# A change to a kernel

A Trainium2 kernel in Tile for eight cores. Each change is traced through the code before it is run; then its result is given, and at the end why.

## The inputs

From the reference program:

~~~python
D_MODEL = 1024
BATCH = 1
SEQ = 256
DEPTH = 2
CHUNK = 64
MIX_WIDTH = D_MODEL
N_MIXERS = 4
GROUP_WIDTH = MIX_WIDTH // N_MIXERS
POOL_WINDOWS = (2, 4, 8, 16)
POOL_GROUP = GROUP_WIDTH // len(POOL_WINDOWS)
SGU_HEADS = 4
SGU_BLOCK = 128
SGU_HEAD_DIM = GROUP_WIDTH // SGU_HEADS
LRU_BLOCKS = 4
LRU_BLOCK_DIM = GROUP_WIDTH // LRU_BLOCKS
CONV_WIDTH = 4
LRU_C = 8.0
HGRN_HEADS = 4
HGRN_HEAD_DIM = GROUP_WIDTH // HGRN_HEADS
N_IN_SLICES = 9
IN_WIDTH = N_IN_SLICES * GROUP_WIDTH
D_FF = 7 * D_MODEL // 2
N_EXPERTS = 8
TOP_K = 2
N_DENSE = (DEPTH + 1) // 2
N_MOE = DEPTH // 2
EPS = 1e-6
MIN_FORGET = 1e-30
kernel_name = 'hybrid_stream_block'
~~~

The reference program's inputs, by name, type and shape, before any split over the cores:

~~~text
x: bfloat16 [1, 256, 1024]
c: bfloat16 [1, 1024]
w_mod: bfloat16 [2, 1024, 6144]
b_mod: bfloat16 [2, 6144]
norm_mix: bfloat16 [2, 1024]
norm_ffn: bfloat16 [2, 1024]
norm_final: bfloat16 [1024]
w_in: bfloat16 [2, 1024, 2304]
w_out: bfloat16 [2, 1024, 1024]
pool_w: bfloat16 [2, 4, 64, 64]
pool_scale: bfloat16 [2, 256]
pool_out_norm: bfloat16 [2, 256]
sgu_ws: bfloat16 [2, 4, 128, 128]
sgu_b: bfloat16 [2, 4, 128]
sgu_out_norm: bfloat16 [2, 256]
conv_w: bfloat16 [2, 4, 256]
conv_b: bfloat16 [2, 256]
lru_wa: bfloat16 [2, 4, 64, 64]
lru_ba: bfloat16 [2, 256]
lru_wx: bfloat16 [2, 4, 64, 64]
lru_bx: bfloat16 [2, 256]
lru_lambda: bfloat16 [2, 256]
lru_out_norm: bfloat16 [2, 256]
hgrn_gamma: bfloat16 [2, 256]
hgrn_out_norm: bfloat16 [2, 256]
ffn_w1: bfloat16 [1, 1024, 3584]
ffn_w3: bfloat16 [1, 1024, 3584]
ffn_w2: bfloat16 [1, 3584, 1024]
router_w: bfloat16 [1, 1024, 8]
router_b: bfloat16 [1, 8]
moe_w1: bfloat16 [1, 8, 1024, 3584]
moe_w3: bfloat16 [1, 8, 1024, 3584]
moe_w2: bfloat16 [1, 8, 3584, 1024]
~~~

## The kernel

This version passes the check below. Parts that the changes do not touch are left out, as marked.

~~~python
import numpy as np
import ml_dtypes
import concourse.bass as bass
import concourse.tile as tile
from concourse import mybir
from concourse.dve_ops import TENSOR_MUL_SAT
BF = mybir.dt.bfloat16
F32 = mybir.dt.float32
AF = mybir.ActivationFunctionType
OP = mybir.AluOpType
G8 = [list(range(8))]
H4 = ("core_a", "core_b")
A8 = ("core_a", "core_b", "hbm")
EPS = 1e-6
def input_shard_spec():
    return {
        "w_mod": (None, None, A8),
        "b_mod": (None, A8),
        "w_out": (None, None, A8),
        "pool_w": (None, H4, None, None),
        "pool_scale": (None, H4),
        "sgu_ws": (None, H4, None, None),
# ... lines 23 to 38 left out
def _tables():
# ... lines 40 to 52 left out
    for L in (1, 2, 4, 8):
        lv.append((s // (2 * L) == t // (2 * L)) & (s % (2 * L) < L) & (t % (2 * L) >= L))
    for i, m in enumerate(lv):
        m6[:, i, :] = np.tile(m.astype(np.float32), (4, 1))
# ... lines 57 to 69 left out
    iot = np.tile(np.arange(1, 257, dtype=np.float32)[None, :], (128, 1))
# ... lines 71 to 74 left out
def kernel(tc, ins, outs):
    nc = tc.nc
    V, S, PE, GP, SP = nc.vector, nc.scalar, nc.tensor, nc.gpsimd, nc.sync
    ET = mybir.EngineType
    out = outs[0]
    cnp, pnp = _tables()
    ctab = nc.inline_tensor(cnp, name="ctab")
    ptab = nc.inline_tensor(pnp, name="ptab")
    NB = 14
    I32 = mybir.dt.int32
    with tc.sbuf_pool(name="cst", bufs=1) as cst, tc.sbuf_pool(name="wk", bufs=1) as wk, \
            tc.sbuf_pool(name="wt", bufs=1) as wp, tc.psum_pool(name="ps", bufs=8) as pp, \
            tc.manual_schedule(engines={ET.Activation, ET.PE, ET.DVE, ET.Pool}):
        def ps():
            return pp.tile([128, 512], F32, name="ps", tag="ps")
        def psb():
            return pp.tile([128, 1024], BF, name="psb", tag="ps")
        def t_(name, shape, dt=F32, pool=wk, **kw):
            return pool.tile(shape, dt, name=name, tag=kw.pop("tag", name), **kw)
        def c_(name, shape, dt=BF):
            return cst.tile(shape, dt, name=name, tag=name)
        gate = [None]
        def ld(out_, in_):
            d = SP.dma_start(out=out_, in_=in_)
            if gate[0] is not None:
                tc.add_manual_dep(d.ins, gate[0].ins.name,
                                  mybir.DependencyInfo(mybir.DependencyClass.Sync, mybir.DependencyReason.DATA),
                                  reason="pace the weight loads")
            return d
        def wtile(name, shape):
            return wp.tile(shape, BF, name=name, tag="mw", bufs=NB)
        def load_mod(l, mid=None):
            v = ins["w_mod"][l].rearrange("(k p) n -> p k n", p=128)
            w = [wtile(f"wm{l}{q}", [128, 8, 384]) for q in range(2)]
            for q in range(2):
                ld(w[q][:], v[:, :, q * 384:(q + 1) * 384])
                if mid is not None and q == 0:
                    mid()
            return w
# ... lines 114 to 117 left out
        GP.dma_start(out=c8[:], in_=ins["c"][0].rearrange("(k p) -> k p", p=128))
        con = c_("con", [128, cnp.shape[1]])
        S.dma_start(out=con[:, 0:128], in_=ctab[:, 0:128])
        vrow, prow = c_("vrow", [52, 128]), c_("prow", [34, 128])
        GP.memset(prow[:], 0.0)
        def vrows():
            SP.dma_start(out=vrow[0:12, :], in_=ins["b_mod"][:, :].rearrange("l (m p) -> (l m) p", p=128))
            SP.dma_start(out=vrow[12:28, :], in_=ins["norm_mix"][:, :].rearrange("l (k p) -> (l k) p", p=128))
            SP.dma_start(out=vrow[28:44, :], in_=ins["norm_ffn"][:, :].rearrange("l (k p) -> (l k) p", p=128))
            SP.dma_start(out=vrow[44:52, :], in_=ins["norm_final"][:].rearrange("(k p) -> k p", p=128))
        wm0 = load_mod(0, lambda: vrows())
# ... lines 129 to 141 left out
        FS = (5, 6, 3, 8, 4, 1)
        def load_wf(l, wf=None, parts=range(6)):
            wf = wf or wtile(f"wf{l}", [128, 8, 384])
            v = ins["w_in"][l].rearrange("(k p) n -> p k n", p=128)
            for i in parts:
                ld(wf[:, :, i * 64:(i + 1) * 64], v[:, :, bass.ds(FS[i] * 256 + sp_h * 64, 64)])
            return wf
        def load_wtk(l):
            wtk = wtile(f"wtk{l}", [128, 8, 384])
            v = ins["w_in"][l].rearrange("(k p) n -> p k n", p=128)
            ld(wtk[:, :, 0:256], v[:, :, 512:768])
            ld(wtk[:, :, 256:320], v[:, :, bass.ds(sp_h * 64, 64)])
            ld(wtk[:, :, 320:384], v[:, :, bass.ds(7 * 256 + sp_h * 64, 64)])
            return wtk
        def load_wout(l):
            w = t_("wo", [128, 8, 128], BF)
            v = ins["w_out"][l].rearrange("(m h q) n -> m q h n", m=4, q=64)
            for m in range(4):
                ld(w[(m % 2) * 64:(m % 2) * 64 + 64, m // 2::2, :], v[m])
            return w
        wf0 = load_wf(0, None, range(0, 3))
        SP.dma_start(out=prow[16:24, 0:64], in_=ins["conv_w"][:, :, :].rearrange("l k c -> (l k) c"))
        SP.dma_start(out=prow[26:28, 0:64], in_=ins["lru_ba"][:, :])
        SP.dma_start(out=prow[26:28, 64:128], in_=ins["lru_bx"][:, :])
        SP.dma_start(out=prow[28:30, 0:64], in_=ins["lru_lambda"][:, :])
        SP.dma_start(out=prow[30:32, 0:64], in_=ins["pool_scale"][:, :])
        for hf in range(2):
            SP.dma_start(out=prow[24:26, hf * 64:hf * 64 + 64], in_=ins["conv_b"][:, :])
            SP.dma_start(out=prow[32:34, hf * 64:hf * 64 + 64], in_=ins["hgrn_gamma"][:, :])
        for m, nme in enumerate(("pool_out_norm", "sgu_out_norm", "lru_out_norm", "hgrn_out_norm")):
            GP.dma_start(out=prow[(m // 2) * 8:(m // 2) * 8 + 8, (m % 2) * 64:(m % 2) * 64 + 64], in_=ins[nme][:, :].rearrange("l (h q) -> (l h) q", q=64))
        wtk0 = wtile("wtk0", [128, 8, 384])
        win = [(wf0, wtk0), None]
        def small(eng, tl, src):
            eng.dma_start(out=tl, in_=src)
        wax, ws = c_("wax", [64, 2, 128]), c_("ws", [128, 2, 128])
        small(GP, wax[:, :, 0:64], ins["lru_wa"][:, 0].rearrange("l i j -> i l j"))
        small(GP, wax[:, :, 64:128], ins["lru_wx"][:, 0].rearrange("l i j -> i l j"))
        small(GP, ws[:], ins["sgu_ws"][:, 0].rearrange("l t s -> t l s"))
        pw, sgb = c_("pw", [64, 2, 64]), c_("sgb", [1, 2, 128])
        gain, pm = c_("gain", [128, 2, 8]), c_("pm", [128, 2, 256])
        rw, rb = c_("rw", [128, 8, 8]), c_("rb", [1, 8])
        wo = [None, None]
        def later_loads():
            v = ins["w_in"][0].rearrange("(k p) n -> p k n", p=128)
            load_wf(0, wf0, range(3, 6))
            ld(con[:, 128:], ctab[:, 128:])
            ld(wtk0[:, :, 0:256], v[:, :, 512:768])
            ld(wtk0[:, :, 256:320], v[:, :, bass.ds(sp_h * 64, 64)])
            ld(wtk0[:, :, 320:384], v[:, :, bass.ds(7 * 256 + sp_h * 64, 64)])
            ld(pm[:], ptab[bass.ds(sp_h, 1)].rearrange("o p b t -> p (o b) t"))
            ld(pw[:], ins["pool_w"][:, 0].rearrange("l i j -> i l j"))
            ld(sgb[:], ins["sgu_b"][:, 0:1].rearrange("l o t -> o l t"))
        ones, ones64, RS1, xpad = c_("ones", [128, 128]), c_("ones64", [128, 64]), c_("RS1", [128, 256]), c_("xpad", [64, 259])
        zt = c_("zt", [128, 128])
        V.memset(ones[:], 1.0)
        V.memset(ones64[:], 1.0 / 64)
# ... lines 199 to 206 left out
        V.tensor_copy(id32[:], ident)
        def warm(n):
            p_ = ps()
            for _ in range(n):
                PE.matmul(p_[:], wz[:, 0:128], wz[:], start=True, stop=True)
        def rsq(dst, src, tmp):
            S.activation(tmp, src, AF.Ln, bias=EPS)
            S.activation(dst, tmp, AF.Exp, scale=-0.5)
        def sil2(dst, th, x):
            V.scalar_tensor_tensor(dst, th, 1.0, x, OP.add, OP.mult)
# ... lines 217 to 225 left out
        ssx = c_("ssx", [128, 2], F32)
        for b in range(2):
            junk = wk.tile([128, 1024], BF, name="junk", tag="sq")
# ... lines 229 to 231 left out
        cth = c_("cth", [128, 8], F32)
        S.activation(cth[:], cps[:, 0:8], AF.Tanh, scale=0.5)
        cact = c_("cact", [128, 8])
        sil2(cact[:], cth[:], cps[:, 0:8])
        S.preload_act_table_set("natural_log_exp_and_others")
        def collective(dst, src, **kw):
            with tc.collective(replica_groups=G8, shared_outs=[dst], sems=1) as cc:
                (r,) = cc.sems
                n = cc.remote_dma_broadcast_einops(dst, src, remote_sem=r, **kw)
                cc.wait_inc(r, n, acquire=[dst])
        def reduce_own(part, tag, meanwhile=None):
            got = t_("got" + tag, [128, 8, 256], BF, tag=tag)
            collective(got[:], part[:], rearrange="R p S t -> S p R t")
            if meanwhile is not None:
                meanwhile()
            p_ = ps()
            for r in range(8):
                PE.matmul(p_[:, 0:256], ident, got[:, r, :], start=(r == 0), stop=(r == 7))
            return p_
        mo_gate = []
        def do_mod(l, w):
            mp = ps()
            for m in range(6):
                for k in range(8):
                    PE.matmul(mp[:, m:m + 1], w[m // 3][:, k, (m % 3) * 128:(m % 3) * 128 + 128], cact[:, k:k + 1], start=(k == 0), stop=(k == 7))
            mo = c_(f"mo{l}", [128, 6], F32)
            mg = V.scalar_tensor_tensor(mo[:], mp[:, 0:6], 0.5, bmod[:, l, :], OP.mult, OP.add)
            mc = c_(f"mc{l}", [128, 8, 6], F32)
            mo_gate.append(mg)
            collective(mc[:], mo[:], repeat="R p m -> S p R m")
            return mc
        def mod_cols(l, mc):
            mcf = mc[:].rearrange("p r m -> p (r m)")
            gc = c_(f"gc{l}", [128, 2, 8], F32)
            V.scalar_tensor_tensor(gc[:, 0, :], mcf[:, 8:16], 1.0, nmix[:, l, :], OP.add, OP.mult)
            shb = c_(f"shb{l}", [128, 2, 8])
            V.tensor_copy(shb[:, 0, :], mcf[:, 0:8])
            i_ = V.tensor_copy(shb[:, 1, :], mcf[:, 24:32])
            V.scalar_tensor_tensor(gc[:, 1, :], mcf[:, 32:40], 1.0, nffn[:, l, :], OP.add, OP.mult)
            go = c_(f"go{l}", [128, 2], F32)
            V.tensor_copy(go[:, 0:1], mcf[:, bass.ds(v_pid + 16, 1)])
            V.tensor_copy(go[:, 1:2], mcf[:, bass.ds(v_pid + 40, 1)])
            return mcf, gc, shb, go, i_
        xown = c_("xown", [128, 256], F32)
        V.tensor_copy(xown[:], xall[:, bass.ds(v_pid, 1), 0:256].rearrange("p o t -> p (o t)"))
# ... lines 277 to 286 left out
        lbt, hc = c_("lbt", [128, 1], F32), c_("hc", [128, 4], F32)
        def derive_params():
            p_ = psb()
            PE.transpose(p_[:, 0:34], prow[:], ident[0:34, 0:34])
            V.tensor_copy(pcf[:], p_[:, 0:34])
            V.tensor_copy(gain[:].rearrange("p l (h a) -> p a l h", a=2), p_[:, 0:16].rearrange("p (a l h) -> p a l h", a=2, l=2))
            V.tensor_scalar(baxh[:], pcf[:, 26:28], 0.5, None, OP.mult)
        def derive_taps(l):
            for k in range(4):
                GP.tensor_scalar(cdg[:, l, k, :].rearrange("p (a c) -> p a c", a=2), ident[0:64, 0:64].unsqueeze(1).to_broadcast([64, 2, 64]), cvwf[:, l, k:k + 1], None, OP.mult)
        def derive_ws():
            for l in range(2):
                p_ = psb()
                PE.transpose(p_[:, 0:128], ws[:, l, :], ident)
                V.tensor_mul(wsT[:, l, :], p_[:, 0:128], tri)
        def derive_tanh():
            V.tensor_sub(lbt[:], gam[:, 1:2], gam[:, 0:1])
            S.activation(lbt[:], lbt[:], AF.Tanh, scale=0.5)
            V.tensor_scalar(hc[:, 0:1], lbt[:], -0.25, 0.25, OP.mult, OP.add)
            V.tensor_scalar(hc[:, 1:2], lbt[:], 0.25, 0.75, OP.mult, OP.add)
            V.tensor_scalar(hc[:, 2:3], lbt[:], 0.125, -0.125, OP.mult, OP.add)
            V.tensor_scalar(hc[:, 3:4], lbt[:], -0.125, 0.125, OP.mult, OP.add)
        def derive_log():
            V.scalar_tensor_tensor(la[:], lam, -1.0, lam, OP.mult, OP.min)
            S.activation(la[:], la[:], AF.Exp)
            S.activation(la[:], la[:], AF.Ln, bias=1.0)
            V.tensor_scalar(lamf[:], lam, 0.0, None, OP.min)
            V.tensor_sub(c2[:], lamf[:], la[:])
            V.tensor_scalar(c2[:], c2[:], 4.0, None, OP.mult)
            V.tensor_scalar(c16[:], c2[:], 2.0, None, OP.mult)
        def norm(ss):
            ln = wk.tile([128, 2], F32, name="nln", tag="nln", bufs=2)
            rs = wk.tile([128, 2], F32, name="nrs", tag="nrs", bufs=2)
            si = wk.tile([128, 2], BF, name="nsi", tag="nsi", bufs=2)
            S.activation(ln[:], ss, AF.Ln, scale=1.0 / 1024, bias=EPS)
            S.activation(rs[:], ln[:], AF.Exp, scale=-0.5)
            S.activation(si[:], ln[:], AF.Exp, scale=0.5)
            return rs, si
        def token_ss(xa):
            ss = wk.tile([128, 2], F32, name="nss", tag="nss", bufs=2)
            i_ = V.tensor_reduce(ss[:], xa[:, :, 256:260].bitcast(F32).rearrange("p r b -> p b r"), mybir.AxisListType.X, OP.add)
            return ss[:]
        def split_r(rs):
            rh = wk.tile([128, 2, 2], BF, name="nrh", tag="nrh", bufs=2)
            V.tensor_copy(rh[:, 0, :], rs[:])
            V.tensor_sub(rh[:, 1, :], rs[:], rh[:, 0, :])
            return rh
        def spread_r(rh):
            p_ = ps()
            for b in range(2):
                for i in range(2):
                    PE.matmul(p_[:, b * 128:(b + 1) * 128], rh[:, i, b:b + 1].to_broadcast([128, 128]), ident, start=(i == 0), stop=(i == 1))
            R_ = t_("R_", [128, 256])
            V.tensor_copy(R_[:], p_[:, 0:256])
            return R_
        def spread_s(si):
            p_ = ps()
            for b in range(2):
                PE.matmul(p_[0:1, b * 128:(b + 1) * 128], si[:, b:b + 1], ident, start=True, stop=True)
            srow = t_("srow", [1, 256], BF)
            S.copy(srow[:], p_[0:1, 0:256])
            return srow
        p_ = psb()
        PE.transpose(p_[:, 0:52], vrow[:], ident[0:52, 0:52])
        V.tensor_copy(vcf[:], p_[:, 0:52])
        mod = [None, None]
        mc0 = do_mod(0, wm0)
        gate[0] = mo_gate[0]
        PM = {}
        for L in (1, 2, 4, 8, 16, 32, 64):
            PM[L] = c_(f"PM{L}", [128, 2, 128], F32)
            GP.memset(PM[L][:], 1.0)
        later_loads()
        rs0, _si = norm(ssx[:])
        R0 = spread_r(split_r(rs0))
        R0b = t_("R0b", [128, 256], BF)
        S.copy(R0b[:], R0[:])
        xr0 = t_("xr0", [128, 8, 256], BF, tag="ys")
        for k in range(8):
            V.tensor_mul(xr0[:, k, :], xall[:, k, 0:256], R0b[:])
        derive_params()
        warm(10)
        derive_log()
        derive_taps(0)
        derive_taps(1)
        mod[0] = mod_cols(0, mc0)
        def gained(xa, g):
            xg = t_("xg", [128, 8, 256], BF)
            for k in range(8):
                V.tensor_scalar(xg[:, k, :], xa[:, k, 0:256], g[:, k:k + 1], None, OP.mult)
            return xg
        def bias_rows(sh, ws_):
            rows = []
            for i, w in enumerate(ws_):
                n = w.shape[2]
                p_ = ps()
                for k in range(8):
                    PE.matmul(p_[0:1, 0:n], sh[:, k:k + 1], w[:, k, :], start=(k == 0), stop=(k == 7))
                r_ = wk.tile([1, n], BF, name="brow", tag=f"brow{i}", bufs=1)
                S.copy(r_[:], p_[0:1, 0:n])
                rows.append(r_)
            return rows
        def share(psrc, g, at_x=None):
            xs_ = t_("xs", [128, 130])
            xs = xs_[:].bitcast(BF)
            V.scalar_tensor_tensor(xs[:, 0:256], psrc, g, xown[:], OP.mult, OP.add)
            sqx = t_("sqx", [128, 256], BF)
            V.tensor_mul(sqx[:], xs[:, 0:256], xs[:, 0:256])
# ... lines 395 to 404 left out
            warm(8)
            return xa
        moe = []
        def load_moe(cnt_):
            for _ in range(cnt_):
                i = len(moe)
                if i < 14:
                    w = wtile(f"mw{i}", [128, 2, 8, 256])
                    e, q = i // 7, i % 7
                    for n, nme in enumerate(("moe_w1", "moe_w3")):
                        ld(w[:, n], ins[nme][0, e].rearrange("(k p) n -> p k n", p=128)[:, :, q * 256:(q + 1) * 256])
                else:
                    w = wtile(f"mw{i}", [128, 14, 256])
                    q, e = (i - 14) // 2, (i - 14) % 2
                    for n in range(2):
                        ld(w[:, n * 7:n * 7 + 7, :], ins["moe_w2"][0, e].rearrange("(f p) n -> p f n", p=128)[:, n * 7:n * 7 + 7, q * 256:(q + 1) * 256])
                moe.append(w)
        def mixers(l, xa, ss, at_y=None, at_x=None, fill=lambda: None, filled=None):
            wf, wtk = win[l]
            mcf, gc, shb, go, _ = mod[l]
            if l == 0:
                xg = t_("xg", [128, 8, 256], BF)
                for k in range(8):
                    V.tensor_scalar(xg[:, k, :], xr0[:, k, :], gc[:, 0, k:k + 1], mcf[:, k:k + 1], OP.mult, OP.add)
            else:
                rs, si = norm(ss)
                xg = t_("xg", [128, 8, 256], BF)
                rh = None
                for k in range(8):
                    if k == 4:
                        rh = split_r(rs)
                    V.tensor_scalar(xg[:, k, :], xa[:, k, 0:256], gc[:, 0, k:k + 1], None, OP.mult)
            def feat(c0):
                p_ = ps()
                for k in range(8):
                    PE.matmul(p_[:, 0:256], wf[:, k, c0:c0 + 128], xg[:, k, :], start=(k == 0), stop=(l == 0 and k == 7))
                return p_
            def feat_bias(p_, c0):
                if l:
                    PE.matmul(p_[:, 0:256], brow[0][0:1, c0:c0 + 128], srow[0:1, :], start=False, stop=True)
            def toks(p_, b, ks):
                for k in ks:
                    PE.matmul(p_[:, 0:384], xg[:, k, b * 128:(b + 1) * 128], wtk[:, k, :], start=(k == 0), stop=(l == 0 and k == 7))
                if l and ks[-1] == 7:
                    PE.matmul(p_[:, 0:384], srow[0:1, b * 128:(b + 1) * 128], brow[1][0:1, :], start=False, stop=True)
            psC = feat(0)
            if l:
                srow = spread_s(si)
                R = spread_r(rh)
            feat_bias(psC, 0)
            psB = feat(128)
            feat_bias(psB, 128)
            S.preload_act_table_set("exp_and_others")
            thH = t_("thH", [128, 2, 128])
            Qr = t_("Qr", [128, 128])
            if l:
                vH = t_("vH", [128, 2, 128])
                for w in (1, 0):
                    for b in range(2):
                        V.tensor_mul(vH[b * 64:b * 64 + 64, w, :], psC[w * 64:w * 64 + 64, b * 128:(b + 1) * 128], R[w * 64:w * 64 + 64, b * 128:(b + 1) * 128])
                S.activation(thH[:], vH[:], AF.Tanh, scale=0.5)
                V.tensor_mul(xpad[:, 3:259], psB[0:64, 0:256], R[0:64, :])
                sil2(Qr[:], thH[:, 0, :], vH[:, 0, :])
            else:
                for w in (1, 0):
                    for b in range(2):
                        S.activation(thH[b * 64:b * 64 + 64, w, :], psC[w * 64:w * 64 + 64, b * 128:(b + 1) * 128], AF.Tanh, scale=0.5)
                V.tensor_copy(xpad[:, 3:259], psB[0:64, 0:256])
                for b in range(2):
                    sil2(Qr[b * 64:b * 64 + 64, :], thH[b * 64:b * 64 + 64, 0, :], psC[0:64, b * 128:(b + 1) * 128])
            Fp = t_("Fp", [128, 256])
            if l == 0:
                V.tensor_scalar(Fp[:, 0:128], thH[:, 1, :], 0.5, 0.5, OP.mult, OP.add)
            else:
                V.tensor_scalar(Fp[:, 0:128], thH[:, 1, :], hc[:, 0:1], hc[:, 1:2], OP.mult, OP.add)
            V.tensor_scalar(Fp[:, 0:128], Fp[:, 0:128], 1e-30, None, OP.max)
            P = {1: Fp[:, 0:128]}
            off, L = 128, 1
            def pm_fill(L):
                n = 64 // L
                pv = P[L].rearrange("p (n s) -> p n s", s=2)
                kv = PM[L][:, 0, :].rearrange("p (n s l) -> p n s l", s=2, l=L)
                qv = PM[L][:, 1, :].rearrange("p (n s l) -> p n s l", s=2, l=L)
                GP.tensor_copy(kv[:, :, 0, :], pv[:, :, 1:2].to_broadcast([128, n, L]))
                GP.tensor_copy(qv[:, :, 1, :], pv[:, :, 0:1].to_broadcast([128, n, L]))
            pm_fill(1)
            KQ = wk.tile([128, 2, 128], F32, name="KQ", tag="KQ", bufs=5)
            between = [lambda: V.tensor_mul(KQ[:, 1, :], Qr[:], P[1]),
                       lambda: V.tensor_scalar(KQ[:, 0, :], P[1], -0.5, 0.5, OP.mult, OP.add)]
            while L < 64:
                n = 64 // L
                P[2 * L] = Fp[:, off:off + n]
                pv = P[L].rearrange("p (n s) -> p n s", s=2)
                V.tensor_mul(P[2 * L], pv[:, :, 0], pv[:, :, 1])
                if between:
                    between.pop(0)()
                off += n
                L *= 2
                pm_fill(L)
            wos = t_("wos", [128, 8, 128], BF)
            GP.tensor_mul(wos[:], wo[l][:], gain[:, l, :].unsqueeze(2).to_broadcast([128, 8, 128]))
            if l:
                vg = t_("vg", [128, 256])
                V.tensor_mul(vg[64:128, :], psB[64:128, 0:256], R[64:128, :])
            psA = feat(256)
            feat_bias(psA, 256)
            psT = [ps(), ps()]
            toks(psT[0], 0, range(0, 2))
# ... lines 513 to 517 left out
            xcb = t_("xcb", [64, 256], BF)
            S.activation(xcb[:], psX[0:64, 0:256], AF.Identity, bias=cvbf[0:64, l:l + 1])
            S.activation(xc2[64:128, :], psX[64:128, 0:256], AF.Identity, bias=cvbf[64:128, l:l + 1])
            thg = t_("thg", [128, 256])
            S.activation(thg[64:128, :], vg[64:128, :] if l else psB[64:128, 0:256], AF.Tanh, scale=0.5)
            psG = ps()
            PE.matmul(psG[:, 0:256], wax[:, l, :], xcb[:], start=True, stop=True)
            thG = t_("thG", [128, 256])
            S.activation(thG[:], psG[:, 0:256], AF.Tanh, scale=0.5, bias=baxh[:, l:l + 1])
            aa = t_("aa", [64, 256])
            S.activation(aa[:], thG[0:64, :], AF.Exp, scale=c2[:, l:l + 1], bias=c2[:, l:l + 1])
            st = t_("st", [64, 256])
            S.activation(st[:], thG[0:64, :], AF.Exp, scale=c16[:, l:l + 1], bias=c16[:, l:l + 1])
            S.preload_act_table_set("gelu_apprx_tanh_and_others")
            psS, psF = [ps(), ps()], (psX[:, 256:384], psG[:, 256:384])
            def diag(idx, Kt, Qt):
                for b in range(2):
                    for qd in range(4):
                        c0 = qd * 32
                        PE.matmul(psS[b][c0:c0 + 32, idx * 32:idx * 32 + 32], Kt[b * 64:b * 64 + 64, c0:c0 + 32],
                                  Qt[b * 64:b * 64 + 64, c0:c0 + 32], start=True, stop=True)
            def off_blocks(L, KQ):
                for b in range(2):
                    for c0 in range(0, 128, 2 * L):
                        PE.matmul(psF[b][c0:c0 + L, c0 + L:c0 + 2 * L], KQ[b * 64:b * 64 + 64, 0, c0:c0 + L],
                                  KQ[b * 64:b * 64 + 64, 1, c0 + L:c0 + 2 * L], start=True, stop=True)
            def up(L):
                nk = wk.tile([128, 2, 128], F32, name="KQ", tag="KQ", bufs=5)
                V.tensor_mul(nk[:], KQ[:], PM[L][:])
                return nk
            for b in range(2):
                PE.matmul(psF[b], zt[b * 64:b * 64 + 64, :], zt[b * 64:b * 64 + 64, :], start=True, stop=True)
            diag(0, KQ[:, 0, :], Qr)
            diag(1, KQ[:, 0, :], KQ[:, 1, :])
            KQ = up(1)
            toks(psT[1], 1, range(0, 3))
            diag(2, KQ[:, 0, :], KQ[:, 1, :])
            KQ = up(2)
            toks(psT[1], 1, range(3, 6))
            uu = t_("uu", [128, 256])
            if l:
                vA = t_("vA", [128, 256])
                V.tensor_mul(vA[:], psA[:, 0:256], R[:])
            vf = t_("vf", [128, 2, 256])
            tok = t_("tok", [128, 2, 128], BF)
            S.activation(vf[:, 0, :], psT[0][:, 0:256], AF.Gelu_apprx_tanh, scale=rs[:, 0:1] if l else 1.0)
            S.activation(tok[:, 0, :], psT[0][:, 256:384], AF.Copy, scale=rs[:, 0:1] if l else 1.0)
            S.activation(uu[:], vA[:] if l else psA[:, 0:256], AF.Gelu_apprx_tanh)
            diag(3, KQ[:, 0, :], KQ[:, 1, :])
            KQ = up(4)
            toks(psT[1], 1, range(6, 8))
            S.activation(vf[:, 1, :], psT[1][:, 0:256], AF.Gelu_apprx_tanh, scale=rs[:, 1:2] if l else 1.0)
            S.activation(tok[:, 1, :], psT[1][:, 256:384], AF.Copy, scale=rs[:, 1:2] if l else 1.0)
            diag(4, KQ[:, 0, :], KQ[:, 1, :])
            og = t_("og", [128, 256])
            sil2(og[64:128, :], thg[64:128, :], vg[64:128, :] if l else psB[64:128, 0:256])
            KQ = up(8)
            off_blocks(16, KQ)
            KQ = up(16)
            off_blocks(32, KQ)
            sm = t_("sm", [128, 2, 5, 32])
            for b in range(2):
                V.tensor_mul(sm[:, b], psS[b][:, 0:160].rearrange("p (l t) -> p l t", l=5), m5)
            KQ = up(32)
            sr = t_("sr", [128, 2, 32])
            V.tensor_reduce(sr[:], sm[:].rearrange("p b l t -> p b t l"), mybir.AxisListType.X, OP.add)
            Sd = t_("Sd", [128, 2, 4, 32], BF)
            V.tensor_mul(Sd[:], qm.unsqueeze(1).to_broadcast([128, 2, 4, 32]), sr[:].unsqueeze(2).to_broadcast([128, 2, 4, 32]))
            gx = t_("gx", [64, 256])
            sil2(gx[:], thG[64:128, :], xc2[64:128, :])
            V.tensor_scalar(st[:], st[:], 1.0, 1.0, OP.min, OP.subtract)
            off_blocks(64, KQ)
            Sf = t_("Sf", [128, 2, 128], BF)
            for b in range(2):
                S.copy(Sf[:, b, :], psF[b])
            S.preload_act_table_set("natural_log_exp_and_others")
            Kx, Qx = t_("Kx", [64, 128]), t_("Qx", [64, 128])
            V.tensor_mul(Qx[:], KQ[64:128, 1, :], PM[64][64:128, 1, :])
            V.tensor_mul(Kx[:], KQ[0:64, 0, :], PM[64][0:64, 0, :])
            for _ in range(3):
                fill()
            ps3 = ps()
            PE.matmul(ps3[:, 0:128], Kx[:], Qx[:], start=True, stop=True)
            s3 = t_("s3", [128, 128], BF)
            V.tensor_copy(s3[:], ps3[:, 0:128])
            y2 = t_("y2", [128, 2, 256], BF)
            psD = ps()
            for b in range(2):
                PE.matmul(psD[0:64, 0:256], tok[:, b, 0:64], pm[:, b, :], start=(b == 0), stop=(b == 1))
            psO = ps()
            for b in range(2):
                oo = psO[64:128, b * 128:(b + 1) * 128]
                vt = tok[:, b, 64:128]
                PE.matmul(oo, vt, Sd[:, b].rearrange("p q t -> p (q t)"), start=True, stop=False)
                PE.matmul(oo, vt, Sf[:, b, :], start=False, stop=(b == 0))
                if b == 1:
                    PE.matmul(oo, tok[:, 0, 64:128], s3[:], start=False, stop=True)
            if l == 0:
                derive_ws()
            mv = t_("mv", [128, 2, 2])
            for b in range(2):
                bs = wk.tile([128, 6], F32, name="bs", tag="bs", bufs=2)
                V.bn_stats(bs[:], vf[:, b, :])
                V.bn_aggr(mv[:, b, :], bs[:])
            dT = t_("dT", [64, 256], BF)
            V.tensor_copy(dT[:], psD[0:64, 0:256])
            sqo = t_("sqo", [128, 256], BF)
            S.activation(sqo[64:128, :], psO[64:128, 0:256], AF.Square)
            S.activation(st[:], st[:], AF.Ln, scale=-0.25, bias=1e-37)
            S.activation(st[:], st[:], AF.Exp, scale=0.5)
            rsq(mv[:, :, 1], mv[:, :, 1], mv[:, :, 1])
            psN = ps()
            PE.matmul(psN[64:128, 0:256], ones64[64:128, :], sqo[64:128, :], start=True, stop=True)
            rso = t_("rso", [128, 256])
            rsq(rso[64:128, :], psN[64:128, 0:256], rso[64:128, :])
            psP = ps()
            PE.matmul(psP[0:64, 0:256], pw[:, l, :], dT[:], start=True, stop=True)
            S.activation(y2[0:64, 0, :], psP[0:64, 0:256], AF.Copy, scale=pscf[:, l:l + 1])
            V.scalar_tensor_tensor(og[64:128, :], psO[64:128, 0:256], 0.5, og[64:128, :], OP.mult, OP.mult)
            V.tensor_mul(gx[:], gx[:], st[:])
            hh = t_("hh", [64, 256])
            V.tensor_tensor_scan(hh[:], aa[:], gx[:], 0.0, OP.mult, OP.add)
            GP.tensor_mul(y2[0:64, 1, :], uu[0:64, :], hh[:])
            for _ in range(3):
                fill()
            vn = t_("vn", [128, 2, 64], BF)
            psZ = ps()
            for b in range(2):
                V.tensor_scalar(vn[:, b, :], vf[:, b, bass.ds(v_h * 64, 64)], mv[:, b, 0:1], mv[:, b, 1:2], OP.subtract, OP.mult)
                zz = psZ[64:128, b * 128:(b + 1) * 128]
                PE.matmul(zz, ones[0:1, 0:64], sgb[:, l, :], start=True, stop=False)
# ... lines 649 to 653 left out
            if l == 0:
                ld(f2[:], ins["ffn_w2"][0].rearrange("(f p) n -> p f n", p=112))
                load_moe(1)
            else:
                load_moe(2)
            yg = t_("yg", [128, 8, 256], BF)
            collective(yg[:], ysd[:], repeat="R p t -> S p R t")
            if filled is not None:
                filled()
            after = at_y() if at_y is not None else None
            warm(6 if l == 0 else 9)
            sq = t_("sq", [128, 8, 256], BF)
            V.tensor_mul(sq[:, 0:8:2, :], yg[:, 0:8:2, :], yg[:, 0:8:2, :])
            S.activation(sq[0:64, 1:8:2, :], yg[0:64, 1:8:2, :], AF.Square)
            if after is not None:
                after()
            RS0 = t_("RS0", [128, 256], BF)
            for j in range(2):
                p_ = ps()
                if j == 0:
# ... lines 674 to 676 left out
                    rsq(RS0[:], p_[:, 0:256], rl[:])
                else:
                    for hh_ in range(4):
                        PE.matmul(p_[0:64, 0:256], blk[0:64, 0:64], sq[0:64, 2 * hh_ + 1, :], start=(hh_ == 0), stop=(hh_ == 3))
# ... lines 681 to 689 left out
            return share(psY[:, 0:256], go[:, 0:1], at_x)
        def reduce_share(part, go, at_rs, at_x):
            p_ = reduce_own(part, "sq", at_rs)
            return share(p_[:, 0:256], go[:, 1:2], at_x)
# ... lines 694 to 696 left out
        for w in (f1t, f3t):
            GP.memset(w[:, 3584:3600], 0.0)
        f1, f3 = (w[:, 0:3584].rearrange("p (k n) -> p k n", k=8) for w in (f1t, f3t))
        f2 = wtile("f2", [112, 4, 1024])
        ld(f1[:], ins["ffn_w1"][0].rearrange("(k p) n -> p k n", p=128))
        ld(f3[:], ins["ffn_w3"][0].rearrange("(k p) n -> p k n", p=128))
        brow = [None, None]
        fb = []
        late = {}
        def fb_fill():
            if not fb:
                fb.extend([ps(), 0])
            p_, n = fb
            i, f = n // 4, n % 4
            for k in range(8):
                PE.matmul(p_[:, n:n + 1], (f1t, f3t)[i][:, k * 448 + f * 112:k * 448 + f * 112 + 128], mod[0][2][:, 1, k:k + 1], start=(k == 0), stop=(k == 7))
            fb[1] += 1
        fbc = c_("fbc", [112, 8], F32)
        def at_y0():
            fb_fill()
            while fb[1] < 8:
                fb_fill()
            return lambda: V.tensor_copy(fbc[:], fb[0][0:112, 0:8])
        def mod_fill():
            if "mp" not in late:
                late["mp"], late["m"] = ps(), 0
            m = late["m"]
            if m == 6:
                return
            for k in range(8):
                PE.matmul(late["mp"][:, m:m + 1], wm1[m // 3][:, k, (m % 3) * 128:(m % 3) * 128 + 128], cact[:, k:k + 1], start=(k == 0), stop=(k == 7))
            late["m"] = m + 1
        def mod_send():
            mo = c_("mo1", [128, 6], F32)
            V.scalar_tensor_tensor(mo[:], late["mp"][:, 0:6], 0.5, bmod[:, 1, :], OP.mult, OP.add)
            late["mc"] = c_("mc1", [128, 8, 6], F32)
            collective(late["mc"][:], mo[:], repeat="R p m -> S p R m")
        xa = mixers(0, xall, ssx[:], at_y=at_y0, fill=mod_fill, filled=mod_send)
        mcf, gc, shb, go, _ = mod[0]
        ss = token_ss(xa)
        rs, _si = norm(ss)
        xg = gained(xa, gc[:, 1, :])
        rh = split_r(rs)
        win[1] = (load_wf(1), load_wtk(1))
        small(SP, rw[:], ins["router_w"][0].rearrange("(k p) e -> p k e", p=128))
        small(SP, rb[:], ins["router_b"][:, :])
# ... lines 743 to 746 left out
        R = None
        pf = []
        for f in range(4):
# ... lines 750 to 754 left out
            if f == 0:
                R = spread_r(rh)
            vv = wk.tile([112, 2, 256], BF, name="vv", tag="vv", bufs=2)
            V.tensor_mul(vv[:], p_[0:112, :].rearrange("p (i t) -> p i t", i=2), R[0:112, 0:256].unsqueeze(1).to_broadcast([112, 2, 256]))
            s_ = wk.tile([112, 256], BF, name="sil", tag="sil", bufs=2)
            S.activation(s_[:], vv[:, 0, :], AF.Silu, bias=fbc[:, f:f + 1])
            V.scalar_tensor_tensor(hid[:, f, :], vv[:, 1, :], fbc[:, 4 + f:5 + f], s_[:], OP.add, OP.mult)
        mod[1] = mod_cols(1, late["mc"])
# ... lines 763 to 793 left out
        def at_rs():
            brow[:] = bias_rows(mod[1][2][:, 0, :], win[1])
        xa = reduce_share(part, go, at_rs, prep_router)
        ss = token_ss(xa)
        load_moe(5)
        xa = mixers(1, xa, ss)
        mcf, gc, shb, go, _ = mod[1]
        ss = token_ss(xa)
        rs, _si = norm(ss)
# ... lines 803 to 819 left out
        def turn_x(b):
            p_ = psb()
            for k in range(8):
                PE.transpose(p_[:, k * 128:(k + 1) * 128], xa[:, k, b * 128:(b + 1) * 128], ident)
            pt.append(p_)
# ... lines 825 to 839 left out
        def onehot(e):
            for b in range(2):
                V.tensor_scalar(Pm[:, e, b, :], iot, rk[:, b, e:e + 1], None, OP.is_equal)
        rpe, rs_, rv, rx = [], [], [], []
        def counts(e, which):
            for eng, lst in which:
                n_ = eng.value_load(cnt[0:1, e:e + 1], min_val=1, max_val=256)
                r_ = eng.shape_register(e)
                eng.move_shape([r_], [[(1, n_)]])
                lst.append(r_)
        hg = [t_("hg0", [128, 8, 256], BF, tag="xg"), t_("hg1", [128, 8, 256], BF, tag="ys")]
        def gather(e):
            for k in range(8):
                p_ = ps()
                for b in range(2):
                    PE.matmul(p_[:, 0:256].shape_from_register(rpe[e]), xtok[:, b, k * 128:(k + 1) * 128], Pm[:, e, b, :].shape_from_register(rpe[e]), start=(b == 0), stop=(b == 1))
                if k % 2:
                    S.activation(hg[e][:, k, :].shape_from_register(rs_[e]), p_[:, 0:256].shape_from_register(rs_[e]), AF.Identity, scale=gc[:, 1, k:k + 1], bias=mcf[:, 24 + k:25 + k])
                else:
                    V.tensor_scalar(hg[e][:, k, :].shape_from_register(rv[e]), p_[:, 0:256].shape_from_register(rv[e]), gc[:, 1, k:k + 1], mcf[:, 24 + k:25 + k], OP.mult, OP.add)
# ... lines 860 to 886 left out
        for e in range(2):
            for f in range(14):
# ... lines 889 to 893 left out
                s_ = wk.tile([128, 256], BF, name="silm", tag="silm", bufs=2)
# ... lines 895 to 912 left out
        def stage2(dp):
            for e in range(2):
                w = moe[14 + dp * 2 + e]
                for d in (2 * dp, 2 * dp + 1):
                    p_ = ps()
                    for f in range(14):
                        PE.matmul(p_[:, 0:256].shape_from_register(rpe[e]), w[:, f, (d % 2) * 128:(d % 2) * 128 + 128],
                                  hid[f][:, e, :].shape_from_register(rpe[e]), start=(f == 0), stop=(f == 13))
                    if d % 2:
                        V.tensor_copy(yf[e][:, d, :].shape_from_register(rv[e]), p_[:, 0:256].shape_from_register(rv[e]))
                    else:
                        S.activation(yf[e][:, d, :].shape_from_register(rs_[e]), p_[:, 0:256].shape_from_register(rs_[e]), AF.Copy)
        def turn(dp):
            p_ = psb()
            yt = t_(f"yt{dp}", [128, 2, 4, 128], BF, tag=("hid0", "wos")[dp % 2])
            for i in range(2):
                for eh in range(4):
                    c0 = (i * 4 + eh) * 128
                    PE.transpose(p_[:, c0:c0 + 128], yf[eh // 2][:, 2 * dp + i, (eh % 2) * 128:(eh % 2) * 128 + 128], ident)
            V.tensor_copy(yt[:, 0], p_[:, 0:512].rearrange("p (h t) -> p h t", h=4))
            S.copy(yt[:, 1], p_[:, 512:1024].rearrange("p (h t) -> p h t", h=4))
            return yt
        def scatter(dp, yt):
            p_ = ps()
            for i in range(2):
                for n, eh in enumerate((0, 2, 1, 3)):
                    e, hf = eh // 2, eh % 2
                    o_, c_m = p_[:, i * 256:(i + 1) * 256], Cm[:, e, hf, :]
                    if hf:
                        o_, c_m = o_.shape_from_register(rx[e]), c_m.shape_from_register(rx[e])
                    PE.matmul(o_, yt[:, i, eh, :], c_m, start=(n == 0), stop=(n == 3))
            (V.tensor_copy if dp % 2 else S.copy)(part[:, 2 * dp:2 * dp + 2, :], p_[:].rearrange("p (k t) -> p k t", k=2))
# ... lines 945 to 969 left out
        xa = t_("xall", [128, 8, 130])
        collective(xa[:], xs_[:], repeat="R p t -> S p R t")
        xa = xa[:].bitcast(BF)
        rs, _si = norm(token_ss(xa))
# ... lines 974 to 981 left out
~~~

## The check

Each version is built for the chip and then run in the instruction-level simulator with its race detector on. The run must end, and the outputs must be finite and agree with the reference within bounds. A version can fail by a data race, a semaphore race, a deadlock, NaN or inf, wrong values, a read of memory that it has not written, or a refusal by the build. The simulator fills memory that was never written with NaN and refuses most reads of bytes that still belong to an earlier tile. Tile gives a tile its slot at its first write; tiles of one tag take their slots in the order in which the code first writes them, while other ready work may be reordered; a deadlock over slots is found when the kernel is built.

## Change 1, to the kernel above

~~~diff
--- before.py
+++ after.py
@@ -159,7 +159,6 @@
             for m in range(4):
                 ld(w[(m % 2) * 64:(m % 2) * 64 + 64, m // 2::2, :], v[m])
             return w
-        wf0 = load_wf(0, None, range(0, 3))
         SP.dma_start(out=prow[16:24, 0:64], in_=ins["conv_w"][:, :, :].rearrange("l k c -> (l k) c"))
         SP.dma_start(out=prow[26:28, 0:64], in_=ins["lru_ba"][:, :])
         SP.dma_start(out=prow[26:28, 64:128], in_=ins["lru_bx"][:, :])
@@ -168,6 +167,7 @@
         for hf in range(2):
             SP.dma_start(out=prow[24:26, hf * 64:hf * 64 + 64], in_=ins["conv_b"][:, :])
             SP.dma_start(out=prow[32:34, hf * 64:hf * 64 + 64], in_=ins["hgrn_gamma"][:, :])
+        wf0 = load_wf(0, None, range(0, 3))
         for m, nme in enumerate(("pool_out_norm", "sgu_out_norm", "lru_out_norm", "hgrn_out_norm")):
             GP.dma_start(out=prow[(m // 2) * 8:(m // 2) * 8 + 8, (m % 2) * 64:(m % 2) * 64 + 64], in_=ins[nme][:, :].rearrange("l (h q) -> (l h) q", q=64))
         wtk0 = wtile("wtk0", [128, 8, 384])
@@ -185,10 +185,10 @@
         def later_loads():
             v = ins["w_in"][0].rearrange("(k p) n -> p k n", p=128)
             load_wf(0, wf0, range(3, 6))
-            ld(con[:, 128:], ctab[:, 128:])
             ld(wtk0[:, :, 0:256], v[:, :, 512:768])
             ld(wtk0[:, :, 256:320], v[:, :, bass.ds(sp_h * 64, 64)])
             ld(wtk0[:, :, 320:384], v[:, :, bass.ds(7 * 256 + sp_h * 64, 64)])
+            ld(con[:, 128:], ctab[:, 128:])
             ld(pm[:], ptab[bass.ds(sp_h, 1)].rearrange("o p b t -> p (o b) t"))
             ld(pw[:], ins["pool_w"][:, 0].rearrange("l i j -> i l j"))
             ld(sgb[:], ins["sgu_b"][:, 0:1].rearrange("l o t -> o l t"))
@@ -249,9 +249,11 @@
                 PE.matmul(p_[:, 0:256], ident, got[:, r, :], start=(r == 0), stop=(r == 7))
             return p_
         mo_gate = []
-        def do_mod(l, w):
+        def do_mod(l, w, mid):
             mp = ps()
             for m in range(6):
+                if m == 3:
+                    mid()
                 for k in range(8):
                     PE.matmul(mp[:, m:m + 1], w[m // 3][:, k, (m % 3) * 128:(m % 3) * 128 + 128], cact[:, k:k + 1], start=(k == 0), stop=(k == 7))
             mo = c_(f"mo{l}", [128, 6], F32)
@@ -260,10 +262,12 @@
             mo_gate.append(mg)
             collective(mc[:], mo[:], repeat="R p m -> S p R m")
             return mc
-        def mod_cols(l, mc):
+        def mod_cols(l, mc, first=None):
             mcf = mc[:].rearrange("p r m -> p (r m)")
             gc = c_(f"gc{l}", [128, 2, 8], F32)
             V.scalar_tensor_tensor(gc[:, 0, :], mcf[:, 8:16], 1.0, nmix[:, l, :], OP.add, OP.mult)
+            if first is not None:
+                first(mcf, gc)
             shb = c_(f"shb{l}", [128, 2, 8])
             V.tensor_copy(shb[:, 0, :], mcf[:, 0:8])
             i_ = V.tensor_copy(shb[:, 1, :], mcf[:, 24:32])
@@ -306,10 +310,11 @@
             V.tensor_scalar(hc[:, 1:2], lbt[:], 0.25, 0.75, OP.mult, OP.add)
             V.tensor_scalar(hc[:, 2:3], lbt[:], 0.125, -0.125, OP.mult, OP.add)
             V.tensor_scalar(hc[:, 3:4], lbt[:], -0.125, 0.125, OP.mult, OP.add)
-        def derive_log():
+        def derive_log_a():
             V.scalar_tensor_tensor(la[:], lam, -1.0, lam, OP.mult, OP.min)
             S.activation(la[:], la[:], AF.Exp)
             S.activation(la[:], la[:], AF.Ln, bias=1.0)
+        def derive_log_b():
             V.tensor_scalar(lamf[:], lam, 0.0, None, OP.min)
             V.tensor_sub(c2[:], lamf[:], la[:])
             V.tensor_scalar(c2[:], c2[:], 4.0, None, OP.mult)
@@ -350,30 +355,32 @@
         PE.transpose(p_[:, 0:52], vrow[:], ident[0:52, 0:52])
         V.tensor_copy(vcf[:], p_[:, 0:52])
         mod = [None, None]
-        mc0 = do_mod(0, wm0)
+        R0b = t_("R0b", [128, 256], BF)
+        def mid():
+            R0 = spread_r(split_r(norm(ssx[:])[0]))
+            S.copy(R0b[:], R0[:])
+        mc0 = do_mod(0, wm0, mid)
         gate[0] = mo_gate[0]
-        PM = {}
-        for L in (1, 2, 4, 8, 16, 32, 64):
-            PM[L] = c_(f"PM{L}", [128, 2, 128], F32)
-            GP.memset(PM[L][:], 1.0)
         later_loads()
-        rs0, _si = norm(ssx[:])
-        R0 = spread_r(split_r(rs0))
-        R0b = t_("R0b", [128, 256], BF)
-        S.copy(R0b[:], R0[:])
+        derive_params()
+        derive_log_a()
         xr0 = t_("xr0", [128, 8, 256], BF, tag="ys")
         for k in range(8):
             V.tensor_mul(xr0[:, k, :], xall[:, k, 0:256], R0b[:])
-        derive_params()
-        warm(10)
-        derive_log()
+        derive_log_b()
         derive_taps(0)
-        derive_taps(1)
-        mod[0] = mod_cols(0, mc0)
+        PM = {}
+        for L in (1, 2, 4, 8, 16, 32, 64):
+            PM[L] = c_(f"PM{L}", [128, 2, 128])
+            GP.memset(PM[L][:], 1.0)
+        warm(8)
         def gained(xa, g):
             xg = t_("xg", [128, 8, 256], BF)
             for k in range(8):
-                V.tensor_scalar(xg[:, k, :], xa[:, k, 0:256], g[:, k:k + 1], None, OP.mult)
+                if k in (5, 7):
+                    S.activation(xg[:, k, :], xa[:, k, 0:256], AF.Copy, scale=g[:, k:k + 1])
+                else:
+                    V.tensor_scalar(xg[:, k, :], xa[:, k, 0:256], g[:, k:k + 1], None, OP.mult)
             return xg
         def bias_rows(sh, ws_):
             rows = []
@@ -421,19 +428,27 @@
                 moe.append(w)
         def mixers(l, xa, ss, at_y=None, at_x=None, fill=lambda: None, filled=None):
             wf, wtk = win[l]
-            mcf, gc, shb, go, _ = mod[l]
+            xg = t_("xg", [128, 8, 256], BF)
             if l == 0:
-                xg = t_("xg", [128, 8, 256], BF)
-                for k in range(8):
-                    V.tensor_scalar(xg[:, k, :], xr0[:, k, :], gc[:, 0, k:k + 1], mcf[:, k:k + 1], OP.mult, OP.add)
+                def first(mcf, gc):
+                    for k in range(8):
+                        if k in (3, 5, 7):
+                            S.activation(xg[:, k, :], xr0[:, k, :], AF.Identity, scale=gc[:, 0, k:k + 1], bias=mcf[:, k:k + 1])
+                        else:
+                            V.tensor_scalar(xg[:, k, :], xr0[:, k, :], gc[:, 0, k:k + 1], mcf[:, k:k + 1], OP.mult, OP.add)
+                mod[0] = mod_cols(0, mc0, first)
+                mcf, gc, shb, go, _ = mod[l]
             else:
+                mcf, gc, shb, go, _ = mod[l]
                 rs, si = norm(ss)
-                xg = t_("xg", [128, 8, 256], BF)
                 rh = None
                 for k in range(8):
                     if k == 4:
                         rh = split_r(rs)
-                    V.tensor_scalar(xg[:, k, :], xa[:, k, 0:256], gc[:, 0, k:k + 1], None, OP.mult)
+                    if k in (5, 7):
+                        S.activation(xg[:, k, :], xa[:, k, 0:256], AF.Copy, scale=gc[:, 0, k:k + 1])
+                    else:
+                        V.tensor_scalar(xg[:, k, :], xa[:, k, 0:256], gc[:, 0, k:k + 1], None, OP.mult)
             def feat(c0):
                 p_ = ps()
                 for k in range(8):
@@ -456,7 +471,7 @@
             feat_bias(psB, 128)
             S.preload_act_table_set("exp_and_others")
             thH = t_("thH", [128, 2, 128])
-            Qr = t_("Qr", [128, 128])
+            Qr = t_("Qr", [128, 128], BF)
             if l:
                 vH = t_("vH", [128, 2, 128])
                 for w in (1, 0):
@@ -488,7 +503,7 @@
                 GP.tensor_copy(kv[:, :, 0, :], pv[:, :, 1:2].to_broadcast([128, n, L]))
                 GP.tensor_copy(qv[:, :, 1, :], pv[:, :, 0:1].to_broadcast([128, n, L]))
             pm_fill(1)
-            KQ = wk.tile([128, 2, 128], F32, name="KQ", tag="KQ", bufs=5)
+            KQ = wk.tile([128, 2, 128], BF, name="KQ", tag="KQ", bufs=5)
             between = [lambda: V.tensor_mul(KQ[:, 1, :], Qr[:], P[1]),
                        lambda: V.tensor_scalar(KQ[:, 0, :], P[1], -0.5, 0.5, OP.mult, OP.add)]
             while L < 64:
@@ -503,6 +518,8 @@
                 pm_fill(L)
             wos = t_("wos", [128, 8, 128], BF)
             GP.tensor_mul(wos[:], wo[l][:], gain[:, l, :].unsqueeze(2).to_broadcast([128, 8, 128]))
+            if l == 0:
+                derive_taps(1)
             if l:
                 vg = t_("vg", [128, 256])
                 V.tensor_mul(vg[64:128, :], psB[64:128, 0:256], R[64:128, :])
@@ -542,7 +559,7 @@
                         PE.matmul(psF[b][c0:c0 + L, c0 + L:c0 + 2 * L], KQ[b * 64:b * 64 + 64, 0, c0:c0 + L],
                                   KQ[b * 64:b * 64 + 64, 1, c0 + L:c0 + 2 * L], start=True, stop=True)
             def up(L):
-                nk = wk.tile([128, 2, 128], F32, name="KQ", tag="KQ", bufs=5)
+                nk = wk.tile([128, 2, 128], BF, name="KQ", tag="KQ", bufs=5)
                 V.tensor_mul(nk[:], KQ[:], PM[L][:])
                 return nk
             for b in range(2):
@@ -579,6 +596,9 @@
             for b in range(2):
                 V.tensor_mul(sm[:, b], psS[b][:, 0:160].rearrange("p (l t) -> p l t", l=5), m5)
             KQ = up(32)
+            Kx, Qx = t_("Kx", [64, 128], BF), t_("Qx", [64, 128], BF)
+            V.tensor_mul(Qx[:], KQ[64:128, 1, :], PM[64][64:128, 1, :])
+            V.tensor_mul(Kx[:], KQ[0:64, 0, :], PM[64][0:64, 0, :])
             sr = t_("sr", [128, 2, 32])
             V.tensor_reduce(sr[:], sm[:].rearrange("p b l t -> p b t l"), mybir.AxisListType.X, OP.add)
             Sd = t_("Sd", [128, 2, 4, 32], BF)
@@ -591,15 +611,19 @@
             for b in range(2):
                 S.copy(Sf[:, b, :], psF[b])
             S.preload_act_table_set("natural_log_exp_and_others")
-            Kx, Qx = t_("Kx", [64, 128]), t_("Qx", [64, 128])
-            V.tensor_mul(Qx[:], KQ[64:128, 1, :], PM[64][64:128, 1, :])
-            V.tensor_mul(Kx[:], KQ[0:64, 0, :], PM[64][0:64, 0, :])
             for _ in range(3):
                 fill()
             ps3 = ps()
             PE.matmul(ps3[:, 0:128], Kx[:], Qx[:], start=True, stop=True)
+            mv = t_("mv", [128, 2, 2])
+            for b in range(2):
+                bs = wk.tile([128, 6], F32, name="bs", tag="bs", bufs=2)
+                V.bn_stats(bs[:], vf[:, b, :])
+                V.bn_aggr(mv[:, b, :], bs[:])
             s3 = t_("s3", [128, 128], BF)
             V.tensor_copy(s3[:], ps3[:, 0:128])
+            if l == 0:
+                derive_ws()
             y2 = t_("y2", [128, 2, 256], BF)
             psD = ps()
             for b in range(2):
@@ -612,20 +636,13 @@
                 PE.matmul(oo, vt, Sf[:, b, :], start=False, stop=(b == 0))
                 if b == 1:
                     PE.matmul(oo, tok[:, 0, 64:128], s3[:], start=False, stop=True)
-            if l == 0:
-                derive_ws()
-            mv = t_("mv", [128, 2, 2])
-            for b in range(2):
-                bs = wk.tile([128, 6], F32, name="bs", tag="bs", bufs=2)
-                V.bn_stats(bs[:], vf[:, b, :])
-                V.bn_aggr(mv[:, b, :], bs[:])
             dT = t_("dT", [64, 256], BF)
             V.tensor_copy(dT[:], psD[0:64, 0:256])
-            sqo = t_("sqo", [128, 256], BF)
-            S.activation(sqo[64:128, :], psO[64:128, 0:256], AF.Square)
             S.activation(st[:], st[:], AF.Ln, scale=-0.25, bias=1e-37)
             S.activation(st[:], st[:], AF.Exp, scale=0.5)
             rsq(mv[:, :, 1], mv[:, :, 1], mv[:, :, 1])
+            sqo = t_("sqo", [128, 256], BF)
+            S.activation(sqo[64:128, :], psO[64:128, 0:256], AF.Square)
             psN = ps()
             PE.matmul(psN[64:128, 0:256], ones64[64:128, :], sqo[64:128, :], start=True, stop=True)
             rso = t_("rso", [128, 256])
@@ -638,7 +655,7 @@
             hh = t_("hh", [64, 256])
             V.tensor_tensor_scan(hh[:], aa[:], gx[:], 0.0, OP.mult, OP.add)
             GP.tensor_mul(y2[0:64, 1, :], uu[0:64, :], hh[:])
-            for _ in range(3):
+            for _ in range(3 + 4):
                 fill()
             vn = t_("vn", [128, 2, 64], BF)
             psZ = ps()
@@ -661,7 +678,7 @@
             if filled is not None:
                 filled()
             after = at_y() if at_y is not None else None
-            warm(6 if l == 0 else 9)
+            warm(9)
             sq = t_("sq", [128, 8, 256], BF)
             V.tensor_mul(sq[:, 0:8:2, :], yg[:, 0:8:2, :], yg[:, 0:8:2, :])
             S.activation(sq[0:64, 1:8:2, :], yg[0:64, 1:8:2, :], AF.Square)
@@ -713,7 +730,6 @@
             fb[1] += 1
         fbc = c_("fbc", [112, 8], F32)
         def at_y0():
-            fb_fill()
             while fb[1] < 8:
                 fb_fill()
             return lambda: V.tensor_copy(fbc[:], fb[0][0:112, 0:8])
@@ -722,6 +738,7 @@
                 late["mp"], late["m"] = ps(), 0
             m = late["m"]
             if m == 6:
+                fb_fill()
                 return
             for k in range(8):
                 PE.matmul(late["mp"][:, m:m + 1], wm1[m // 3][:, k, (m % 3) * 128:(m % 3) * 128 + 128], cact[:, k:k + 1], start=(k == 0), stop=(k == 7))
~~~

### Trace

1. Hunks in diff order.
 - `wf0 = load_wf(0, None, range(0, 3))` moves behind the SP loads of `prow`; tag "mw".
 - `later_loads` issues `con[:, 128:]` after the three `wtk0` loads.
 - `do_mod` takes `mid`, called at m == 3, with `mp` open in one "ps" slot.
 - `mod_cols` takes `first`, called after `gc[:, 0, :]` is written.
 - `derive_log` splits into `_a` and `_b`.
 - The prologue moves norm/`R0b` into `mid`, `derive_params` ahead of `xr0`, and the `PM` memsets behind `derive_taps(0)`. `PM` becomes BF, and `warm(10)` becomes `warm(8)`.
 - `gained` and `mixers` put some `xg` slices on `S`; `mod[0]` is built inside `mixers`.
 - `Qr`, `KQ`, `Kx`, `Qx` become BF; `derive_taps(1)` moves behind `wos`.
 - `Kx`/`Qx`, `mv`, `derive_ws` move earlier; `sqo` moves after `rsq(mv...)`.
 - Fills go from 3+3 to 3+7, `mod_fill` falls through to `fb_fill`, and `at_y0` loses one call.

2. Does moving `wf0` change slot order in "mw"? The lines it crosses write only `prow`, which is a `cst` tile. `wm0` is still written before `wf0`, and `wtk0` first in `later_loads`. The sequence is the same. `prow` is still cleared by `GP.memset(prow[:], 0.0)` in earlier program order than its DMAs, so Tile has the write-after-write edge.

3. `con[:, 128:]` later: does a consumer now precede its writer? The load stays inside `later_loads()`, whose call moves only relative to the `PM` memsets and norm. The moved-up readers use `ident`; its use as `ident[0:52, 0:52]` on `vrow` already preceded `later_loads`, so it lies in the ungated load of `con[:, 0:128]` (its definition is left out). `tri`, `m5` and `qm` are first read in `mixers` or `derive_ws`. Nothing overtakes the load.

4. `mid` inside `do_mod`. For m = 0, 1, 2 PE writes `mp[:, 0:3]` from `w[0]`. At m = 3 the order is: `S` runs Ln, Exp, Exp on `ssx`; `V` splits; PE runs four matmuls into its own `ps()`; `V` copies to `R_`; `S` copies `R0b`. PE then continues with columns 3 to 5 from `w[1]`. Can the engines wait in a ring? `S` needs only `ssx`, `V` needs `S`, PE needs `V`, and the later `mg` on `V` needs PE. Each edge points forward in program order. Slots: the `vrow` transpose is released by the `vcf` copy, leaving `mp` and the spread tile, two of eight. Every `mp` column finishes its own eight-step group before the next starts, so the bank-wide clearing of written bits that the Trainium skill's PSUM page describes for a first matmul loses no partial sum. `norm`, `split_r` and `spread_r` are defined above, and `R0b` is bound before `mid`.

5. `derive_params()` now precedes `xr0`. Its `prow` loads are plain `SP.dma_start` calls or GP ones, issued earlier and without `gate`, so the transpose does not wait for `mg`. `derive_log_a` reads `lam`, which an omitted line defines; `derive_params` still precedes it, as it did `derive_log`. `derive_log_b` reads `la` after `_a` wrote it.

6. Who reads `mod[0]` before it exists? `first` writes all eight `xg` slices: 3, 5, 7 on `S`, the others on `V`. It receives `mcf` and `gc` as arguments, and `gc[:, 0, :]` is written just before. `xr0` and `mc0` are bound at kernel scope before `mixers(0, ...)`. `fb_fill` reads `mod[0][2]`, first at the seventh fill, long after the assignment. `[2]` of the returned tuple is `shb`, and `shb[:, 1, :]` is written in `mod_cols`. After the call, `mcf, gc, shb, go, _ = mod[0]` finds the tuple. Lines 694-696 are left out; nothing printed between the old and new place uses `mod[0]`.

7. Are the new `S` operands legal? `AF.Identity` with `[128,1]` F32 scale and bias is the form already in `gather`. `AF.Copy` with a column scale is the form in `tok`. Inputs and outputs are SBUF BF.

8. `PM` in BF. `GP.memset` writes all of it, then `pm_fill` casts the F32 `P[L]` into half the columns. Pool order is `PM` memsets, then `pm_fill(1)`, up to `pm_fill(64)`. All seven keys exist before `mixers`. The forget floor 1e-30 lies within BF's exponent range, and the products `P[2L]` remain F32.

9. Is every matmul pair of one type? `diag(0, KQ[:, 0, :], Qr)` now has BF and BF, as have the later `diag`, `off_blocks` and `ps3`. Quadrant positions are unchanged: `psS[0]` gets rows 0-63, `psS[1]` gets rows 64-127, in separate banks, so different row tiles do not meet in one bank there. In `psF[1]` = the `psG` bank, `wax` uses rows 0-63 and `zt[64:128]` follows. Those two were BF already, and `S` reads of `psG` lie between them under Tile's bank tracking.

10. `KQ` slots: tiles are the first, then up(1), 2, 4, 8, 16, 32, seven in five slots. The sixth, up(16), needs the first, last read by `up(1)` and `diag(1)`. The seventh needs up(1)'s tile, last read by `diag(2)` and `up(2)`. Both precede. `Kx`/`Qx` read the same `KQ` as before, directly after `KQ = up(32)`. Inputs of the `Qx` product both start at partition 64, in one quadrant.

11. How much precision goes? A `KQ` entry passes through up to six rounded multiplications by rounded `PM` values, about 2^-8 relative at most per rounding, roughly 0.5 per cent typical at the deepest level. The scores were already put into BF (`Sd`, `Sf`, `s3`), multiplied with BF `tok`, and the head output is renormalised. The bounds are not printed; a routing flip in the later MoE is a residual risk, but `x` is shared in BF anyway.

12. `derive_taps(1)` writes `cdg[:, 1]` after `wos`; its reader is layer 1's convolution. `derive_taps(0)` stays in the prologue.

13. Fills, l = 0. First loop: m = 0, 1, 2. Second loop of seven: m = 3, 4, 5, then four `fb_fill` with n = 0 to 3, all on `f1t`. `mod_send` finds six columns. `at_y0` runs n = 4 to 7 on `f3t` and `fb[1]` ends at 8, so the removed leading call leaves no column unwritten. For l = 1 `fill` is the empty default.

14. Does holding `fb[0]` longer starve "ps"? At its first write `mp` is open until `mod_send`. `psO`, `psN`, `psP` and `psD` have had their last readers earlier in program order, as have `psS`, `psX` and `psG`. So `mp`, `fb` and then `psZ` are open: three, plus short ones. Even with `warm` and the norm tile, fewer than eight remain open until `after()`.

15. Can PE block on `f1` loads before the `yg` exchange? `ld(f1...)` and `ld(f3...)` are called before `mixers`, and their gate is `mg` of `do_mod`. Printed "mw" tiles to that point, with an evident two for `wm1`, number about nine of fourteen, so no release is needed. The last column reads up to 7·448 + 336 + 128 = 3600, covered by the memset of 3584:3600.

16. `derive_ws` before `psD`: two `psb` tiles, each released by its `V.tensor_mul`, while `mp` stays open and `ps3` has been copied to `s3`. `mv` reads `vf`, written by both Gelu calls earlier. `rsq(mv)` follows on `S`, and `vn` reads it later. `sqo` still precedes `psN`. These reorderings keep producer before consumer.

17. Space falls: `PM` halves from 1024 to 512 bytes per partition for each of seven tiles, and `KQ` halves too.

18. The riskiest new access is the early `fb_fill` in the second fill loop, closed by `mod[0] = mod_cols(0, mc0, first)` at the head of `mixers` and by the loads of `f1` issued before it. No certain fault was found. BF rounding in the decay chain is the main remaining doubt. The forecast is a pass.

Verdict before the run: it passes the check (chance of passing: 85 in 100).

### Result

The version passed the check.

## Why change 1 passed

A near version read memory that it had not written, or went out of bounds:

~~~text
concourse.bass_interp.WorkerFailure: Worker process crashed during simulation: 1 (exit code 1), 2 (exit code 1), 3 (exit code 1), 4 (exit code 1), 5 (exit code 1), 6 (exit code 1), 7 (exit code 1), 8 (exit code 1)
Worker 1 raised RuntimeError: Attempt to read data for sbuf tensor cdg_211 (id: 39) accessed memory that's uninitialized
(The other workers' errors are in this exception's `raised`, and on stderr.)
~~~

From that version to this one:

~~~diff
--- before.py
+++ after.py
@@ -519,4 +519,6 @@
             wos = t_("wos", [128, 8, 128], BF)
             GP.tensor_mul(wos[:], wo[l][:], gain[:, l, :].unsqueeze(2).to_broadcast([128, 8, 128]))
+            if l == 0:
+                derive_taps(1)
             if l:
                 vg = t_("vg", [128, 256])
~~~

A place easily broken was the tap tile `cdg`. Change 1 takes `derive_taps(1)` out of the prologue, where it stood after `derive_taps(0)`, so the layer-1 part of `cdg` needs a new writer.

This version has one: inside `mixers`, after `GP.tensor_mul(wos[:], ...)`, stand `if l == 0:` and `derive_taps(1)`. Its loop over `range(4)` writes `cdg[:, l, k, :]` for `l` = 1 on Pool, from `ident` and `cvwf`, during layer 0. That precedes everything in `mixers(1, xa, ss)`, so Tile has a write before the layer-1 read and can order the two.

The near version differs by exactly those two lines. Without them only `derive_taps(0)` is called, and the run stops with "sbuf tensor cdg_211 (id: 39) accessed memory that's uninitialized" from worker 1; all eight workers crashed, and the other workers' errors are not printed. The message names the tile but not the slice; it is the layer-1 slice, because the two lines write only `cdg[:, 1]` and the run passes with them. The reading instruction is in left-out lines.

The rule comes from the check as stated and from the message: a version can fail by a read of memory that it has not written. On a chip (not run) the taps would be whatever SBUF held, so layer 1's convolution would likely be wrong.

The trace in hindsight. Step 12 decided it: it names `derive_taps(1)` as the writer of `cdg[:, 1]`, with layer 1's convolution as the reader. That reader is left out, so this part was inferred.

Step 10's slot count, recounted, holds: `KQ` makes seven tiles, the first plus six from `up`; the sixth, up(16), takes the first tile's slot, and the seventh, up(32), takes the slot of up(1)'s tile.



Step 15's "about nine of fourteen" and "an evident two for `wm1`" rest on left-out lines. Step 3's place of `ident`, step 5's `lam` and step 14's early slot releases do too. The pass settles the doubts over BF rounding in step 11, for the simulator only, and over slots in steps 14 and 15, at the build.

To carry over. When a call that fills one layer's slice of a shared constant tile is moved out of the prologue, check that it is still called once for each slice, before the first code that reads that slice.
